# A change to a kernel

A Trainium2 kernel in raw Bass. Each change is traced through the code before it is run; then its result is given, and at the end why.

## The inputs

From the reference program:

~~~python
D_MODEL = 1024
BATCH = 1
SEQ = 512
DEPTH = 1
SSM_HEADDIM = 64
SSM_HEADS = 16
SSM_INNER = SSM_HEADS * SSM_HEADDIM
SSM_GROUPS = 2
SSM_HPG = SSM_HEADS // SSM_GROUPS
SSM_STATE = 64
CONV_K = 4
CHUNK = 128
CONV_DIM = SSM_INNER + 2 * SSM_GROUPS * SSM_STATE
ATT_HEADS = 8
ATT_HEADDIM = 128
ATT_INNER = ATT_HEADS * ATT_HEADDIM
Q_BLOCK = 128
N_BRANCHES = 2
EPS = 1e-6
IN_SPLITS = (SSM_INNER, CONV_DIM, SSM_HEADS, ATT_INNER, ATT_INNER, ATT_INNER, ATT_INNER, ATT_HEADS, N_BRANCHES * D_MODEL)
IN_COLS = int(sum(IN_SPLITS))
DEPTH_2 = 2
N_A = DEPTH_2 // 2
N_B = DEPTH_2 - N_A
N_HEADS = 16
HEAD_DIM = D_MODEL // N_HEADS
CONV_W = 31
FFN_DIM = 2816
FFN_CONV_W = 3
PLE_DIM = 256
LN_EPS = 1e-5
DN_ALPHA = (2.0 * DEPTH_2) ** 0.25
DN_BETA = (8.0 * DEPTH_2) ** -0.25
_drawn_inputs = setup_inputs
def setup_inputs(seed=0):
    out = dict(first_inputs(seed))
    for name, value in second_inputs(seed + 1).items():
        if name != "x":
            out[name + "_2"] = value
    return out
def setup_inputs(seed=0):
    import zlib
    import numpy as np
    out = dict(_drawn_inputs(seed))
    spreads = {}
    factors = {'b_ada': 8.0,
     'norm_w': 4.372,
     'conv_b': 25.32,
     'd_skip': 200.0,
     'ssm_norm_w': 6.897,
     'b_gate': 29.973,
     'a_pw1_b_2': 8.0,
     'a_dw_b_2': 6.556,
     'a_ln_g_2': 75.281,
     'a_ln_b_2': 70.806,
     'a_pw2_b_2': 24.338,
     'ffn_conv_b_2': 8.0}
    for name, (base, spread) in spreads.items():
        noise = np.random.default_rng([zlib.crc32(name.encode()), seed]).standard_normal(out[name].shape)
        drawn = base * np.exp(spread * noise) if base else spread * noise
        out[name] = __import__('jax').numpy.asarray(drawn.astype(out[name].dtype))
    for name, factor in factors.items():
        out[name] = (out[name] * factor).astype(out[name].dtype)
    return out
~~~

## The kernel

This version passes the check below. Parts that the changes do not touch are left out, as marked.

~~~python
from contextlib import ExitStack
import numpy as np
import concourse.bass as bass
from concourse import mybir
F32 = mybir.dt.float32
F32R = mybir.dt.float32r
BF16 = mybir.dt.bfloat16
ACT = mybir.ActivationFunctionType
ALU = mybir.AluOpType
AX_X = mybir.AxisListType.X
P = 128
D = 1024
T = 512
# ... lines 14 to 77 left out
class Chain:
    def __init__(self, eng, sem):
        self.eng, self.sem, self.base, self.k = eng, sem, 0, 0
    def did(self, ins):
        ins.then_inc(self.sem, 1)
        self.k += 1
    def settle(self, but=0):
        self.eng.wait_ge(self.sem, self.base + self.k - but)
# ... lines 86 to 104 left out
def build(nc, w, w_ada, w_small, w_ple, p_t, x_t, par, out):
    with ExitStack() as ctx:
# ... lines 107 to 110 left out
        def sem(name):
            return ctx.enter_context(nc.semaphore(name))
# ... lines 113 to 122 left out
        HT = T // 2
        ACC = at("ACC", 188, [P, 2, 2, HT])
        S01 = at("S01", 188, [P, T])
        SQ = at("SQ", 192, [P, 2, T])
        VAR = at("VAR", 196, [P, 2, HT])
# ... lines 128 to 194 left out
        GX = small("GX", [P, KC])
        CSIL = small("CSIL", [P, KC])
        COLS = small("COLS", [P, 7])
        MEANC, ONEC, NEGC, EPS_LN, EPS_RMS, SGN, PAIRC = (COLS[:, i:i + 1] for i in range(7))
        STAT = small("STAT", [P, 3, NT * FOX_HEADS])
        TOK = small("TOK", [P, 3, NT, SSM_HEADS])
        EL = small("EL", [P, HPG, NT])
        AEXP = small("AEXP", [P, 1])
        CSX = small("CSX", [P, T], F32R)
        SEL = small("SEL", [P, 64], F32R)
        TRIR = small("TRIR", [P, P + 1], F32R)
        assert base + o * KB <= nc.sbuf_usable_end, (o, (nc.sbuf_usable_end - base) / KB)
        SWR = at("SWR", A + 84, [P, KC, SMALL])
        SWH = at("SWH", A + 86, [P, KC, SMALL], F32R)
        SWL = at("SWL", A + 88, [P, KC, SMALL], F32R)
        PS = ctx.enter_context(nc.psum_tensor("PS", [P, 8, T], F32))
        NB, MB = PS[:, 4, :], PS[:, 5, :]
        def col(name, i=0, n=1):
            return PAR[:, PCOL[name] + i:PCOL[name] + i + n]
        def dcol(name, i):
            if isinstance(i, int):
                return col(name, i)
            return PAR[:, bass.ds(i + PCOL[name], 1)]
        def rows(t, i, n):
            return t[:, i:i + n, :] if isinstance(i, int) else t[:, bass.ds(i, n), :]
        par_in, x_in, sw_in, c_ready = sem("par_in"), sem("x_in"), sem("sw_in"), sem("c_ready")
        ada_in = [sem(f"ada_in{k}") for k in range(KC)]
        const_ready = sem("const_ready")
        act_own, dve_own, pool_own = sem("act_own"), sem("dve_own"), sem("pool_own")
        raw_in = [sem("raw_in0"), sem("raw_in1")]
        w_hi, w_lo = sem("w_hi"), sem("w_lo")
        slot_done = sem("slot_done")
        tok_done = sem("tok_done")
        bank_free = sem("bank_free")
        sw_hi, sw_lo = sem("sw_hi"), sem("sw_lo")
        ada_sum, ada_ps, ada_ready = sem("ada_sum"), sem("ada_ps"), sem("ada_ready")
        sq_ready, sq_used, std_ready = sem("sq_ready"), sem("sq_used"), sem("std_ready")
        t_ready, hi_ready, h_ready = sem("t_ready"), sem("hi_ready"), sem("h_ready")
        sum_ready, mean_ready, cen_ready = sem("sum_ready"), sem("mean_ready"), sem("cen_ready")
        xc_ready = sem("xc_ready")
        dt_ps, dt_u, dt_e, dt_w, dt_l, dt_x, dt_d, dt_rows = (sem(s) for s in (
            "dt_ps", "dt_u", "dt_e", "dt_w", "dt_l", "dt_x", "dt_d", "dt_rows"))
        tok_ps, tok_ready, bt_ps, bt_ready, cb_ps, cb_ready = (sem(s) for s in (
            "tok_ps", "tok_ready", "bt_ps", "bt_ready", "cb_ps", "cb_ready"))
        xt_ps, xt_used, e_ps, e_exp, ce_ready, st_ps, st_ready = (sem(s) for s in (
            "xt_ps", "xt_used", "e_ps", "e_exp", "ce_ready", "st_ps", "st_ready"))
        seg_ps, seg_ready, seg_exp, mt_ready, y_ps, y_used = (sem(s) for s in (
            "seg_ps", "seg_ready", "seg_exp", "mt_ready", "y_ps", "y_used"))
        zs_ready, yz_ready = sem("zs_ready"), sem("yz_ready")
        sig_ready = sem("sig_ready")
        lg_ready, nm_ready, p_exp, pn_ready, tr_ready, pt_ready, pv_done, ot_ready = (sem(s) for s in (
            "lg_ready", "nm_ready", "p_exp", "pn_ready", "tr_ready", "pt_ready", "pv_done", "ot_ready"))
        za_ready, ya_ready, ya_hi, ya_lo = (sem(s) for s in ("za_ready", "ya_ready", "ya_hi", "ya_lo"))
        mg_ready, mg_hi, mg_lo = sem("mg_ready"), sem("mg_hi"), sem("mg_lo")
        hc_hi, hc_lo, dw_hi, dw_lo, dg_ready, cp_ps = (sem(s) for s in (
            "hc_hi", "hc_lo", "dw_hi", "dw_lo", "dg_ready", "cp_ps"))
        sele_ready = sem("sele_ready")
        cs_ready, csx_hi, csx_lo = sem("cs_ready"), sem("csx_hi"), sem("csx_lo")
        ple_in, ple_hi, ple_lo, pg_ready, pg_used = (sem(s) for s in (
            "ple_in", "ple_hi", "ple_lo", "pg_ready", "pg_used"))
        gc_ready, sl_ready, ff_hi, ff_lo = (sem(s) for s in ("gc_ready", "sl_ready", "ff_hi", "ff_lo"))
        tri_ready = sem("tri_ready")
        sz_ps, sz_exp, sp_ready, sp_hi, sp_lo = (sem(s) for s in (
            "sz_ps", "sz_exp", "sp_ready", "sp_hi", "sp_lo"))
        tri_done, a_ready, sb_pv = (sem(s) for s in ("tri_done", "a_ready", "sb_pv"))
        so_hi, so_lo = sem("so_hi"), sem("so_lo")
        qk_hi = sem("qk_hi")
        s01_ready, m0_ps, d_ready, lsq_ready, lsq_used = (sem(s) for s in (
# ... lines 263 to 268 stand in the diff
        N_X, N_SSM, N_FINAL, N_CONV = range(4)
        LN_OF = {N_CONV: 0}
        LN_AFTER = {"pw2": 0, "down0": 1, "wo": 2, "down1": 3}
        NP = KC // 2
        KH = 4
        def cols(h):
            return slice(h * HT, (h + 1) * HT)
        def pair(t, p, cc=slice(0, T)):
            return t[:, 2 * p:2 * p + 2, cc]
        def per_group(stage):
            return DOWN_S if stage.startswith("down") else 1
        def last_bank(stage):
            return 2 * ((GROUP0[stage] + COUNT[stage] // per_group(stage) - (per_group(stage) == 1)) % 2)
        SIG0, _n = {}, 0
        for s in ("ssm_out", "att_out", "pw1", "gate0", "gate1"):
            SIG0[s] = _n
            _n += COUNT[s]
        K_PART = [range(0), range(0, 4), range(4, 8), range(0)]
        GATE_LAG = 3
        def ple_bank(layer, j):
            return 2 * ((GROUP0[f"gate{layer}"] + 1) % 2) if j % 2 else 6
        SB_OFF = {0: 0, 1: T, 3: T + 3 * P, 2: 2 * T}
        SB_PARTS = (slice(T, SBC), slice(0, T))
        block = ctx.enter_context(nc.Block())
        @block.gpsimd
        def _(pool):
            own = Chain(pool, pool_own)
            own.did(nc.gpsimd.memset(IDENT[:], 0.0))
            own.did(nc.gpsimd.memset(IDB[:], 0.0))
            own.did(nc.gpsimd.memset(M_FOX[:], 0.0))
            own.did(nc.gpsimd.memset(M_SB[:], 0.0))
            own.did(nc.gpsimd.memset(M_SSM[:], 0.0))
            own.did(nc.gpsimd.memset(TRI[:], -1.0))
            own.did(nc.gpsimd.memset(CS[:], 0.0))
            for c, v in ((MEANC, 1.0 / D), (ONEC, 1.0), (NEGC, -1.0), (EPS_LN, LN_EPS), (EPS_RMS, RMS_EPS),
                         (PAIRC, 1.0 / (2 * P))):
                own.did(nc.gpsimd.memset(c, v))
            own.did(nc.gpsimd.memset(SGN[0:32], 1.0))
            own.settle()
            own.did(nc.gpsimd.memset(SGN[32:64], -1.0))
            own.settle()
            def select(t, op, fill, cm, step):
                nc.gpsimd.affine_select(out=t[:], in_=t[:], compare_op=op, fill=fill, base=0,
                                        pattern=[[step, P]], channel_multiplier=cm).then_inc(const_ready, 1)
            select(IDENT, ALU.not_equal, 1.0, 1, -1)
            select(IDB, ALU.not_equal, 1.0, 1, -1)
            select(M_FOX, ALU.is_ge, NEG, 1, -1)
            select(M_SB, ALU.is_gt, NEG, -1, 1)
            select(M_SSM, ALU.is_ge, NEG, -1, 1)
            select(TRI, ALU.is_ge, 0.0, 1, -1)
            for stage in ("pw2", "down0", "wo"):
                i = LN_AFTER[stage]
                for h in range(2):
                    for p in range(NP):
                        pool.wait_ge(lhi_ready, 2 * NP * i + NP * h + p + 1)
                        nc.gpsimd.tensor_tensor(pair(L, p, cols(h)), pair(X, p, cols(h)),
                                                pair(H, p, cols(h)).bitcast(F32), ALU.subtract).then_inc(ln_ready, 1)
        @block.sync
        def _(sp):
            sp.dma_start(PAR[:], par).then_inc(par_in, 16)
            sp.dma_start(X[:], x_t).then_inc(x_in, 16)
            sp.dma_start(SWR[:], w_small).then_inc(sw_in, 16)
            sp.wait_ge(ada_in[KC - 3], 16)
            for g in range(2):
                sp.dma_start(RAW[:, g], w[g]).then_inc(raw_in[g], 16)
            n = NSLOTS - 2
# ... lines 335 to 347 left out
        def _(pe):
# ... lines 349 to 410 left out
            def norm(n):
                for m in range(KC):
                    pe.wait_ge(sq_ready, KC * n + m + 1)
                    nc.tensor.matmul(NB, MEANC.to_broadcast([P, P]), TT[:, m % 2, :], start=m == 0,
                                     stop=m == KC - 1).then_inc(sq_used, 1)
            def mean(n):
                pe.wait_ge(sum_ready, LN_OF[n] + 1)
                nc.tensor.matmul(MB, MEANC.to_broadcast([P, P]), TT[:, 2, :], start=True,
                                 stop=True).then_inc(mean_ready, 1)
            def ln_shift(stage):
                pe.wait_ge(s01_ready, LN_AFTER[stage] + 1)
                nc.tensor.matmul(PS[:, 6, :], PAIRC.to_broadcast([P, P]), S01[:], start=True,
                                 stop=True).then_inc(m0_ps, 1)
            def ln_stats(stage, h):
                pe.wait_ge(st_acc, 2 * LN_AFTER[stage] + h + 1)
                nc.tensor.matmul(PS[:, 4 + h, :], MEANC.to_broadcast([P, P]), ACC[:, h].rearrange("p a t -> p (a t)"),
# ... lines 427 to 446 left out
            def first_slot(stage, after, units, stats_midway):
# ... lines 448 to 450 left out
                for h in range(2):
                    for k in range(KC):
                        if stats_midway and h == 0 and k == 2:
                            ln_stats(after, 1)
                        if k % 2 == 0:
                            pe.wait_ge(ln_ready, 2 * NP * LN_AFTER[after] + NP * h + k // 2 + 1)
# ... lines 457 to 529 left out
            def seg(h):
# ... lines 531 to 535 left out
                nc.tensor.matmul(ps, SEL[:, h:h + 1].to_broadcast([P, P]), CSX[:], start=True, stop=False)
                nc.tensor.matmul(ps, IDB[:], M_SSM[:].unsqueeze(1).to_broadcast([P, NT, P]), start=False,
# ... lines 538 to 570 left out
            def logits(i):
# ... lines 572 to 581 left out
                nc.tensor.matmul(ps[:, 0:n], SEL[:, 32 + h:33 + h].to_broadcast([P, P]), CSX[:, 0:n], start=False,
# ... lines 583 to 690 left out
            def tri(h):
# ... lines 692 to 694 left out
                for ex, ready in ((EXH[h % 2], sp_hi), (EXL[h % 2], sp_lo)):
                    pe.wait_ge(ready, 2 * h + 1)
                    for kc in (1, 2, 3, 0):
                        if kc == 0:
                            pe.wait_ge(ready, 2 * h + 2)
                        for jc in range(kc, NT):
                            o = SB_OFF[kc] + (jc - kc) * P
                            w = T - jc * P
                            lhs = TRIR[:, 0:P] if kc == jc else TRIR[:, P:P + 1].to_broadcast([P, P])
# ... lines 704 to 727 left out
        def _(act):
            own = Chain(act, act_own)
            a = nc.scalar.activation
            tables = nc.scalar.preload_act_table_set
# ... lines 732 to 748 left out
            def squares(n, src, ready=None):
                tables("sqrt_and_others")
# ... lines 751 to 757 left out
                a(TT[:, 2, :], NB, ACT.Sqrt, bias=EPS_LN if n in LN_OF else EPS_RMS).then_inc(std_ready, 1)
            def norm_hi(n, dst, hi, bias=None, func=ACT.Identity, ms=range(KC)):
                for m in ms:
                    act.wait_ge(t_ready, KC * n + m + 1)
                    if bias is None:
                        a(hi[:, m, :], dst[:, m, :], ACT.Copy).then_inc(hi_ready, 1)
                    else:
                        a(hi[:, m, :], dst[:, m, :], func, bias=bias(m))
                        a(dst[:, m, :], dst[:, m, :], func, bias=bias(m)).then_inc(hi_ready, 1)
# ... lines 767 to 770 left out
            a(AEXP[0:SSM_HEADS], PAR[0:SSM_HEADS, PCOL["a_log"]:PCOL["a_log"] + 1], ACT.Exp).then_inc(c_ready, 1)
# ... lines 772 to 778 left out
            for m in range(KC):
                act.wait_ge(t_ready, m + 1)
                a(H[:, m, :], XN[:, m, :], ACT.Identity, bias=ADAV[:, m:m + 1], scale=GX[:, m:m + 1])
                a(XN[:, m, :], XN[:, m, :], ACT.Identity, bias=ADAV[:, m:m + 1],
                  scale=GX[:, m:m + 1]).then_inc(hi_ready, 1)
# ... lines 784 to 789 left out
            tables("silu_and_others")
            slots("xbc", xbc, head=2, tail=1)
            act.wait_ge(dt_u, 2)
            a(SM[0:SMALL, 1, :], SM[0:SMALL, 1, :], ACT.Exp).then_inc(dt_e, 1)
            act.wait_ge(dt_w, 1)
            a(SM[0:SMALL, 3, :], SM[0:SMALL, 2, :], ACT.Ln).then_inc(dt_l, 1)
# ... lines 796 to 800 left out
            a(SM[0:SSM_HEADS, 1, :], SM[0:SSM_HEADS, 1, :], ACT.Exp).then_inc(dt_d, 1)
# ... lines 802 to 804 left out
            for r in range(HPG):
                act.wait_ge(e_ps, r + 1)
                a(EL[:, r, :], PS[:, 6 + r % 2, P - 1::P], ACT.Exp)
                a(CE[:, r, :], PS[:, 6 + r % 2, :], ACT.Exp).then_inc(e_exp, 1)
            def copy(stage, dst, m0, scale):
                def body(s, p):
                    evacuated(s, stage)
                    act.wait_ge(bank_free, s.val(1, GROUP0[stage]))
                    a(rows(dst, s.val(2, m0), 2), PS[:, 2 * p:2 * p + 2, :], ACT.Copy,
                      scale=scale).then_inc(bank_free, 1)
# ... lines 815 to 820 left out
            for h in range(SSM_HEADS):
# ... lines 822 to 826 left out
                a(MT[:, h % 2, :], MT[:, h % 2, :], ACT.Exp).then_inc(seg_exp, 1)
# ... lines 828 to 831 left out
            tables("silu_and_others")
# ... lines 833 to 835 left out
            def gates(stage, bias0, name):
                def body(s, p):
                    evacuated(s, stage)
                    a(TT[:, p, :], PS[:, 2 * p + 1, :], ACT.Sigmoid,
                      bias=dcol(name, s.val(1, bias0))).then_inc(sig_ready, 1)
# ... lines 841 to 863 left out
            tables("sigmoid_and_others")
            slots("ssm_out", gates("ssm_out", 0, "b_gate"))
            slots("v", v_copy("v", VTOK_F, 0), head=COUNT["v"])
            tables("exp_and_others")
# ... lines 868 to 891 left out
            for i in range(n + 2):
# ... lines 893 to 897 left out
                if i < n:
# ... lines 899 to 902 left out
                    a(TT[:, i % 4, 0:w_], PS[:, 4 + i % 2, 0:w_], ACT.Exp, bias=STAT[:, 0, i:i + 1],
# ... lines 904 to 906 left out
                if i % NT == 1 and i // NT >= GATE_LAG and i < n:
                    gated_hi(i // NT - GATE_LAG)
            gated_hi(FOX_HEADS - GATE_LAG)
            za(COUNT["za"] - 1)
            for m in range(FOX_HEADS - GATE_LAG + 1, FOX_HEADS):
                gated_hi(m)
            tables("sigmoid_and_others")
            def att_out(s, p):
                gates("att_out", KC, "b_gate")(s, p)
                act.wait_ge(mg_ready, s.val(1, 1))
                a(rows(MH, s.val(), 1), rows(P1, s.val(), 1), ACT.Copy).then_inc(mg_hi, 1)
            slots("att_out", att_out)
            slots("w_out", lambda s, p: None)
            act.wait_ge(bank_free, GROUP0["w_out"] + COUNT["w_out"])
            squares(N_FINAL, X)
            norm_hi(N_FINAL, X, H)
            def load_ple(layer):
                act.dma_start(PWR[:], w_ple[layer]).then_inc(ple_in, 16)
                act.dma_start(PR[:], p_t[layer]).then_inc(ple_in, 16)
            def split_ple_hi(layer):
                act.wait_ge(ple_in, 32 * (layer + 1))
                a(WPH[:], PWR[:], ACT.Copy)
                a(PPH[:], PR[:], ACT.Copy).then_inc(ple_hi, 1)
            tables("sigmoid_and_others")
            a(DW[:, 0, :], col("dw_w", 0, PE_TAPS * KC), ACT.Copy).then_inc(dw_hi, 1)
            def diagonals(s):
                p = s.odd()
                if not (isinstance(s.val(), int) and s.val() < 2):
                    act.wait_ge(cp_ps, s.val(1, -1))
                for part in range(2):
                    for k in range(PE_TAPS):
                        m = s.val(1, k * KC)
                        w_ = DW[:, part, m:m + 1] if isinstance(m, int) else DW[:, part, bass.ds(m, 1)]
                        ins = a(DG[:, p, part, k, :], IDENT[:], ACT.Identity, scale=w_.bitcast(F32))
                ins.then_inc(dg_ready, 1)
            def pw1(s, p):
                if isinstance(s.val(), int) and s.val() == 0:
                    act.wait_ge(dw_lo, 1)
                diagonals(s)
                gates("pw1", KC, "pw1_b")(s, p)
                act.wait_ge(bank_free, s.val(1, GROUP0["pw1"] + 1))
                q = s.odd()
                a(HCH[:, q:q + 1, :], rows(HC, s.val(), 1), ACT.Copy).then_inc(hc_hi, 1)
            slots("pw1", pw1, head=2)
            act.wait_ge(sum_ready, LN_OF[N_CONV] + 1)
            load_ple(0)
            squares(N_CONV, CV, (cen_ready, KC * LN_OF[N_CONV]))
            tables("silu_and_others")
            norm_hi(N_CONV, CV, YH, lambda m: col("ln_b", m), ACT.Silu)
            split_ple_hi(0)
            def ln_squares(stage, p):
                i = LN_AFTER[stage]
                if p == 0:
                    act.wait_ge(d_ready, 3 * i + 1)
                else:
                    act.wait_ge(bank_free, GROUP0[stage] + p + 1)
                    act.wait_ge(lsq_used, 3 * i + p)
                a(SQ[:], pair(X, p), ACT.Square).then_inc(lsq_ready, 1)
            def ln_half_squares(stage, h):
                i = LN_AFTER[stage]
                act.wait_ge(d_ready, 3 * i + 2 + h)
                if h == 0:
                    act.wait_ge(lsq_used, 3 * i + 3)
                a(SQ[:, :, cols(h)], pair(X, NP - 1, cols(h)), ACT.Square).then_inc(lsq_ready, 1)
            def ln_std(stage, h):
                n = 2 * LN_AFTER[stage] + h + 1
# ... lines 973 to 979 stand in the diff
                    own.did(a(X[:, m, cols(h)], X[:, m, cols(h)], ACT.Identity, bias=b(m), scale=g(m)))
                own.settle()
                a(pair(H, p, cols(h)), pair(X, p, cols(h)), ACT.Copy).then_inc(lhi_ready, 1)
            def mixed(stage, ahead=lambda: None):
                g0 = SLOT0[stage]
                split_hi(Step(0), 1, g0 + 1)
                split_hi(Step(0), 1, g0 + 2)
                ln_squares(stage, 0)
                split_hi(Step(0), 1, g0 + 3)
                ahead()
# ... lines 990 to 996 stand in the diff
            def feed_forward(layer, mix):
                def ple(j):
                    act.wait_ge(pg_ready, KC // 2 * layer + j + 1)
                    b = ple_bank(layer, j)
                    a(PO[:, 2 * j:2 * j + 2, :], PS[:, b:b + 2, :], ACT.Copy).then_inc(pg_used, 1)
                mg, mb = (lambda m: col("mix_g", KC * layer + m)), (lambda m: col("mix_b", KC * layer + m))
                ln_out(mix, 0, 0, mg, mb)
                ln_half_squares(mix, 1)
                ln_out(mix, 0, 1, mg, mb)
                ple(0)
                ln_out(mix, 0, 2, mg, mb)
                ple(1)
                ln_std(mix, 1)
                ln_out(mix, 0, 3, mg, mb)
                split_hi(Step(0), 1, SLOT0[f"gate{layer}"] + 1)
                ln_out(mix, 1, 0, mg, mb)
                ple(2)
                ln_out(mix, 1, 1, mg, mb)
                ple(3)
                ln_out(mix, 1, 2, mg, mb)
                ln_out(mix, 1, 3, mg, mb)
                gate = f"gate{layer}"
                def gate_body(s, p):
                    evacuated(s, gate)
                    act.wait_ge(bank_free, s.val(1, GROUP0[gate]))
                    a(TT[:, 0:2, :], PS[:, 2 * p:2 * p + 2, :], ACT.Sigmoid).then_inc(sig_ready, 1)
                tables("sigmoid_and_others")
                slots(gate, gate_body, head=COUNT[gate], split_first=False)
                up = f"up{layer}"
                def up_body(s, p):
                    act.wait_ge(gc_ready, s.val(1, FC * layer + 1))
                    a(TT[:, p, :], TT[:, 3, :], ACT.Silu).then_inc(sl_ready, 1)
                    act.wait_ge(bank_free, s.val(1, GROUP0[up] + 1))
                    a(rows(FH, s.val(), 1), TT[:, 3:4, :], ACT.Copy).then_inc(ff_hi, 1)
                tables("silu_and_others")
                slots(up, up_body)
                down = f"down{layer}"
                g0 = SLOT0[down]
                for n in range(DOWN_S + 1):
                    split_hi(Step(0), 1, g0 + n + 1)
                ln_squares(down, 0)
                for n in range(DOWN_S + 1, 2 * DOWN_S + 1):
                    split_hi(Step(0), 1, g0 + n + 1)
                ln_squares(down, 1)
                for n in range(2 * DOWN_S + 1, 3 * DOWN_S + 1):
# ... lines 1042 to 1048 stand in the diff
            feed_forward(0, "pw2")
            og, ob = (lambda m: col("out_g", m)), (lambda m: col("out_b", m))
            ln_out("down0", 0, 0, og, ob)
            ln_half_squares("down0", 1)
            ln_out("down0", 0, 1, og, ob)
            ln_out("down0", 0, 2, og, ob)
            ln_std("down0", 1)
            ln_out("down0", 0, 3, og, ob)
            split_hi(Step(0), 1, SLOT0["q1"] + 1)
            for p in range(NP):
                ln_out("down0", 1, p, og, ob)
            def q1_hi(s, p):
                evacuated(s, "q1")
                for u in range(2):
                    for half in range(2):
                        ins = a(QHH[64 * half:64 * half + 64, 4 * s.first + u:4 * s.first + 4:2, :],
                                PS[64 * u:64 * u + 64, 2 * p:2 * p + 2, :], ACT.Copy, scale=float(SB_DIM ** -0.5))
                ins.then_inc(qk_hi, 1)
            def k1_hi(s, p):
                evacuated(s, "k1")
                for u in range(2):
                    ins = a(KS[64 * u:64 * u + 64, 4 * s.first + u:4 * s.first + 4:2, :],
                            PS[64 * u:64 * u + 64, 2 * p:2 * p + 2, :], ACT.Copy)
                ins.then_inc(qk_hi, 1)
            slots("q1", q1_hi, head=COUNT["q1"], split_first=False)
            slots("k1", k1_hi, head=COUNT["k1"])
            act.wait_ge(bank_free, GROUP0["v1"])
            slots("v1", v_copy("v1", VTOK, V_GROUPS), head=COUNT["v1"])
            tables("natural_log_exp_and_others")
            def weights(h):
                flat = PS[:, 4 * (h % 2):4 * (h % 2) + 3, :].rearrange("p b t -> p (b t)")[:, 0:SBC]
                act.wait_ge(tri_done, h + 1)
                a(EX[h % 3][:], flat, ACT.Exp).then_inc(a_ready, 1)
            def sb_out_hi(h):
                pb = (h % 2) * 64
                act.wait_ge(sb_pv, h + 1)
                a(SYH[pb:pb + 64, h // 2, :], PS[pb:pb + 64, 4 * (h % 2) + 3, :], ACT.Copy).then_inc(so_hi, 1)
            for i in range(SB_HEADS + 2):
                if i < SB_HEADS:
                    ex = EX[i % 3]
                    flat = PS[:, 4 * (i % 2):4 * (i % 2) + 3, :].rearrange("p b t -> p (b t)")[:, 0:SBC]
                    act.wait_ge(sz_ps, i + 1)
                    if i >= 3:
                        act.wait_ge(sb_pv, i - 2)
                    own.did(a(ex[:], flat, ACT.Exp))
                    own.settle()
                    for cc in SB_PARTS:
                        a(ex[:, cc], ex[:, cc], ACT.Ln, bias=1.0).then_inc(sz_exp, 1)
                if 1 <= i <= SB_HEADS:
                    weights(i - 1)
                if i >= 2:
                    sb_out_hi(i - 2)
            act.wait_ge(so_lo, SB_HEADS)
            load_ple(1)
            mixed("wo", lambda: split_ple_hi(1))
            feed_forward(1, "wo")
            def finished(h, p):
                act.wait_ge(lt_ready, 2 * NP * LN_AFTER["down1"] + NP * h + p + 1)
                for m in (2 * p, 2 * p + 1):
                    a(X[:, m, cols(h)], X[:, m, cols(h)], ACT.Identity, bias=col("out_b", KC + m),
                      scale=col("out_g", KC + m)).then_inc(out_ready, 1)
            finished(0, 0)
            ln_half_squares("down1", 1)
            finished(0, 1)
            finished(0, 2)
            ln_std("down1", 1)
# ... lines 1115 to 1118 left out
        def _(dve):
# ... lines 1120 to 1122 left out
            def split_lo(s, mul, g):
# ... lines 1124 to 1127 left out
                v.tensor_tensor(WL[:, p], RAW[:, p], WH[:, p].bitcast(F32), ALU.subtract).then_inc(w_lo, 1)
# ... lines 1129 to 1140 left out
            def norm_out(n, src, dst, g, hi=None, lo=None, ms=range(KC)):
                if 0 in ms:
                    dve.wait_ge(std_ready, n + 1)
                    own.did(v.reciprocal(acc, acc))
                    own.settle()
                def low(m):
                    dve.wait_ge(hi_ready, KC * n + m + 1)
                    v.tensor_tensor(lo[:, m, :], dst[:, m, :], hi[:, m, :].bitcast(F32),
                                    ALU.subtract).then_inc(h_ready, 1)
# ... lines 1150 to 1156 left out
            def center(n, src):
                dve.wait_ge(mean_ready, LN_OF[n] + 1)
                for m in range(KC):
                    v.tensor_tensor(src[:, m, :], src[:, m, :], MB, ALU.subtract).then_inc(cen_ready, 1)
# ... lines 1161 to 1166 left out
            v.tensor_tensor(SWL[:], SWR[:], SWH[:].bitcast(F32), ALU.subtract).then_inc(sw_lo, 1)
            for k in range(KC):
                if k == 4:
                    dve.wait_ge(std_ready, N_X + 1)
                    own.did(v.reciprocal(acc, acc))
                    own.settle()
# ... lines 1173 to 1179 left out
                own.settle()
# ... lines 1181 to 1195 left out
            own.settle()
            own.did(v.tensor_scalar(GX[:], ADAV[:, KC:2 * KC], 1.0, None, ALU.add))
            modulation(0)
            own.settle()
            v.tensor_tensor(GX[:], GX[:], col("norm_w", 0, KC), ALU.mult).then_inc(ada_ready, 1)
            for m in range(KC):
                dve.wait_ge(hi_ready, m + 1)
                v.tensor_tensor(L[:, m, :], XN[:, m, :], H[:, m, :].bitcast(F32), ALU.subtract).then_inc(h_ready, 1)
# ... lines 1204 to 1206 left out
            for g in range(SSM_GROUPS):
                ins = v.tensor_copy(SELE[:, :, g * 64:g * 64 + 64], sel[:, g, :].unsqueeze(2).to_broadcast([P, HPG, 64]))
            ins.then_inc(sele_ready, 1)
            def xbc(s, p):
                evacuated(s, "xbc")
                for tap in range(CONV_K):
# ... lines 1213 to 1227 left out
                    if tap < CONV_K - 1:
                        own.settle()
# ... lines 1230 to 1244 left out
            own.settle()
            own.did(v.reciprocal(T0, T0))
            own.did(v.tensor_tensor(T1, T1, E, ALU.mult))
            own.settle()
            own.did(v.tensor_tensor(T0, T0, E, ALU.mult))
            dve.wait_ge(dt_l, 1)
            own.settle()
            own.did(v.tensor_tensor(T0, T0, LN1, ALU.mult))
            own.settle()
            own.did(v.tensor_tensor(T0, T0, T1, ALU.add))
            own.settle()
            own.did(v.scalar_tensor_tensor(LN1, U, 0.0, T0, ALU.max, ALU.add))
            own.settle()
            S = slice(0, SSM_HEADS)
            own.did(v.tensor_scalar(T2[S], LN1[S], AEXP[S], -1.0, ALU.mult, ALU.mult))
            own.settle()
            for c in range(NT):
                cc = slice(c * P, (c + 1) * P)
                own.did(v.tensor_tensor_scan(CS[S, cc], ONEC[S].to_broadcast([SSM_HEADS, P]), T2[S, cc], 0.0, ALU.mult,
                                             ALU.add))
            Fr = slice(32, 32 + FOX_HEADS)
            v.tensor_tensor_scan(CS[Fr, :], ONEC[Fr].to_broadcast([FOX_HEADS, T]), SM[Fr, 3, :], 0.0, ALU.mult,
                                 ALU.add).then_inc(cs_ready, 1)
            own.settle()
            cs = CS[S, :].rearrange("h (c t) -> h c t", c=NT)
            v.tensor_tensor(SM[S, 1, :].rearrange("h (c t) -> h c t", c=NT),
                            cs[:, :, P - 1:P].to_broadcast([SSM_HEADS, NT, P]), cs, ALU.subtract).then_inc(dt_x, 1)
            dve.wait_ge(csx_hi, 1)
            v.tensor_tensor(CSX[64:P], CS[0:64], CSX[0:64].bitcast(F32), ALU.subtract).then_inc(csx_lo, 1)
# ... lines 1274 to 1279 left out
            for i in range(2 * NT):
# ... lines 1281 to 1285 left out
                def scaled(dst, which):
                    return v.tensor_tensor(dst[:, c, fs].rearrange("p (h d) -> p h d", d=SSM_P), ps,
                                           TOK[:, which, c, hs].unsqueeze(2).to_broadcast([P, 8, SSM_P]), ALU.mult)
# ... lines 1289 to 1296 left out
            for c in range(NT - 1):
# ... lines 1298 to 1300 left out
                else:
                    own.did(v.tensor_tensor(ST[:, c, :].rearrange("p (r d) -> p r d", d=SSM_P),
                                            ST[:, c - 1, :].rearrange("p (r d) -> p r d", d=SSM_P),
                                            EL[:, :, c:c + 1].to_broadcast([P, HPG, SSM_P]), ALU.mult))
                    own.settle()
                    v.tensor_tensor(ST[:, c, :], ST[:, c, :], PS[:, 5, :], ALU.add).then_inc(st_ready, 1)
                dve.wait_ge(st_ready, c + 1)
            def seg(h):
# ... lines 1309 to 1311 left out
                v.tensor_tensor(MT[:, h % 2, :].rearrange("p (c t) -> p c t", c=NT),
                                PS[:, 6 + h % 2, :].rearrange("p (c t) -> p c t", c=NT),
                                TOK[:, 0, :, h:h + 1].to_broadcast([P, NT, P]), ALU.subtract).then_inc(seg_ready, 1)
# ... lines 1315 to 1355 left out
            def gated_lo(m):
                dve.wait_ge(ya_hi, m + 1)
                v.tensor_tensor(YLA[:, m, :], QK[:, m, :], YH[:, m, :].bitcast(F32), ALU.subtract).then_inc(ya_lo, 1)
# ... lines 1359 to 1361 left out
            def half_lo(g, half):
# ... lines 1363 to 1365 left out
                ins = v.tensor_tensor(WL[:, g % 2, u], RAW[:, g % 2, u], WH[:, g % 2, u].bitcast(F32), ALU.subtract)
                if half:
                    ins.then_inc(w_lo, 1)
            for i in range(n + 1):
                if i % KC in (3, 4) and i < n:
                    half_lo(SLOT0["za"] + i // KC + 1, i % KC - 3)
                if i < n:
# ... lines 1373 to 1375 left out
                    own.settle()
                    v.tensor_scalar(STAT[:, 0, i:i + 1], STAT[:, 2, i:i + 1], -1.0, None, ALU.mult).then_inc(nm_ready, 1)
                if i:
# ... lines 1379 to 1382 left out
                    own.did(v.reciprocal(STAT[:, 2, j:j + 1], STAT[:, 1, j:j + 1]))
                    own.settle()
# ... lines 1385 to 1403 left out
            def att_out(s, p):
# ... lines 1405 to 1412 left out
                v.tensor_tensor(rows(ML, s.val(), 1), p1, rows(MH, s.val(), 1).bitcast(F32),
                                ALU.subtract).then_inc(mg_lo, 1)
# ... lines 1415 to 1427 left out
            v.tensor_tensor(DW[:, 1, :], col("dw_w", 0, PE_TAPS * KC), DW[:, 0, :].bitcast(F32),
                            ALU.subtract).then_inc(dw_lo, 1)
            own.did(v.memset(acc, 0.0))
            def taps_added(s, ahead, between=None):
# ... lines 1432 to 1437 left out
                own.settle()
                own.did(v.tensor_tensor(TT[:, 2:3, :], TT[:, 2:3, :], cv, ALU.add))
            def pw1(s, p):
# ... lines 1441 to 1448 left out
                for n, k in enumerate(range(PE_TAPS, DW_K)):
# ... lines 1450 to 1455 left out
                    else:
                        own.settle(1)
                        own.did(v.scalar_tensor_tensor(dst, src, w_, dst, ALU.mult, ALU.add))
                    if n == 2:
                        dve.wait_ge(hc_hi, s.val(1, 1))
                        v.tensor_tensor(HCL[:, q:q + 1, :], hc, HCH[:, q:q + 1, :].bitcast(F32),
                                        ALU.subtract).then_inc(hc_lo, 1)
                own.settle()
                both = lambda: own.did(v.tensor_tensor(cv, cv, CVB[:], ALU.add))
                if isinstance(s.val(), int) and s.val() == 0:
                    both()
                    own.settle()
                    own.did(v.memset(acc, 0.0))
                    own.settle()
# ... lines 1470 to 1473 left out
            own.settle()
            taps_added(Step(KC - 1), 0)
            own.settle()
# ... lines 1477 to 1481 left out
            def split_ple_lo(layer):
                dve.wait_ge(ple_hi, layer + 1)
                own.did(v.tensor_tensor(WPL[:], PWR[:], WPH[:].bitcast(F32), ALU.subtract))
                v.tensor_tensor(PPL[:], PR[:], PPH[:].bitcast(F32), ALU.subtract).then_inc(ple_lo, 1)
            split_ple_lo(0)
            def ln_front(stage, first=1.0, ahead=lambda: None):
                i, per, g0, b0 = LN_AFTER[stage], per_group(stage), SLOT0[stage], GROUP0[stage]
                shift = PS[:, 6, :].unsqueeze(1).to_broadcast([P, 2, T])
# ... lines 1490 to 1503 left out
                def squared(p, start=False):
# ... lines 1505 to 1510 left out
                    own.did(v.tensor_tensor(squares, squares, s0, ALU.add))
                    own.settle()
                    v.tensor_tensor(squares, squares, s1, ALU.add).then_inc(lsq_used, 1)
                own.settle()
                splits(0, per)
                dve.wait_ge(slot_done, g0 + per)
                group(0)
                v.tensor_tensor(S01[:], X[:, 0, :], X[:, 1, :], ALU.add).then_inc(s01_ready, 1)
                splits(per, per + 1)
                dve.wait_ge(m0_ps, i + 1)
                v.tensor_tensor(pair(X, 0), pair(X, 0), shift, ALU.subtract).then_inc(d_ready, 1)
                for p in range(1, NP):
                    if first != 1.0:
                        own.did(v.scalar_tensor_tensor(pair(X, p), pair(X, p), first, shift, ALU.mult, ALU.subtract))
                    else:
                        own.did(v.tensor_tensor(pair(X, p), pair(X, p), shift, ALU.subtract))
                splits(per + 1, 2 * per)
                own.settle()
                dve.wait_ge(slot_done, g0 + 2 * per)
                group(1)
                own.did(v.tensor_tensor(sums, halves(X[:, 2, :]), halves(X[:, 3, :]), ALU.add))
                splits(2 * per, 2 * per + 1)
                squared(0, start=True)
                ahead()
                squared(1)
                splits(2 * per + 1, 3 * per)
                dve.wait_ge(slot_done, g0 + 3 * per)
                group(2)
                for m in (4, 5):
                    own.settle()
                    own.did(v.tensor_tensor(sums, sums, halves(X[:, m, :]), ALU.add))
                splits(3 * per, 3 * per + 1)
                squared(2)
                if per > 1:
                    splits(3 * per + 1, 4 * per - 1)
                    dve.wait_ge(slot_done, g0 + 4 * per - 1)
                    group(3)
                    splits(4 * per - 1, 4 * per)
            def ln_half(stage, h):
                i, per = LN_AFTER[stage], per_group(stage)
                x, acc_ = pair(X, NP - 1, cols(h)), ACC[:, h, 0, :]
                if h == 0:
                    dve.wait_ge(half_done, i + 1)
                else:
                    dve.wait_ge(slot_done, SLOT0[stage] + COUNT[stage])
                own.settle()
                v.tensor_tensor(x, x, PS[:, last_bank(stage) + h, :].rearrange("p (u t) -> p u t", u=2),
                                ALU.add).then_inc(d_ready, 1)
                dve.wait_ge(d_ready, 3 * i + 2 + h)
                ins = v.tensor_tensor(acc_, acc_, X[:, 2 * NP - 2, cols(h)], ALU.add)
                if h:
                    ins.then_inc(bank_free, 1)
                    dve.wait_ge(bank_free, GROUP0[stage] + COUNT[stage] // per + (per > 1))
                else:
                    own.did(ins)
                    own.settle()
                own.did(v.tensor_tensor(acc_, acc_, X[:, 2 * NP - 1, cols(h)], ALU.add))
            def ln_half_sums(stage, h):
                i, acc_ = LN_AFTER[stage], ACC[:, h, 1, :]
                dve.wait_ge(lsq_ready, 5 * i + 4 + h)
                dve.wait_ge(lsq_used, 3 * i + 3)
                own.did(v.tensor_tensor(acc_, acc_, SQ[:, 0, cols(h)], ALU.add))
                own.settle()
                v.tensor_tensor(acc_, acc_, SQ[:, 1, cols(h)], ALU.add).then_inc(st_acc, 1)
            def ln_var(stage, h):
                dve.wait_ge(shift_sq, 2 * LN_AFTER[stage] + h + 1)
# ... lines 1577 to 1586 stand in the diff
                v.tensor_tensor(x, x, PS[:, 4 + h, HT:T].unsqueeze(1).to_broadcast([P, 2, HT]),
                                ALU.mult).then_inc(lt_ready, 1)
            def ln_back(stage):
                ln_half(stage, 0)
# ... lines 1591 to 1597 stand in the diff
                ln_scale(0, 1)
                ln_half_sums(stage, 1)
                ln_center(0, 2)
                ln_scale(0, 2)
                ln_center(0, 3)
# ... lines 1603 to 1609 stand in the diff
                    ln_scale(1, p)
            ln_front("pw2")
            def feed_forward(layer, mix):
                ln_back(mix)
                gate = f"gate{layer}"
                def gate_body(s, p):
                    dve.wait_ge(sig_ready, s.val(1, SIG0[gate] + 1))
                    dve.wait_ge(pg_used, s.val(1, COUNT[gate] * layer + 1))
                    own.did(v.tensor_tensor(TT[:, 0:2, :], TT[:, 0:2, :], rows(PO, s.val(2), 2), ALU.mult))
                    own.settle()
                    x = rows(X, s.val(2), 2)
                    free(s, gate, v.scalar_tensor_tensor(x, x, ALPHA, TT[:, 0:2, :], ALU.mult, ALU.add))
                slots(gate, gate_body, per=1, head=COUNT[gate])
                up = f"up{layer}"
                def up_body(s, p):
                    evacuated(s, up)
                    gate_ps = PS[:, 2 * p + 1:2 * p + 2, :]
                    c = TT[:, 3:4, :]
                    if not (isinstance(s.val(), int) and s.val(1, layer) == 0):
                        dve.wait_ge(ff_lo, s.val(1, FC * layer))
                    for d in range(FCONV_K):
                        w_ = dcol("fconv_w", s.val(1, (layer * FCONV_K + FCONV_K - 1 - d) * FC))
                        if d == 0:
                            own.did(v.tensor_scalar(c, gate_ps, w_, dcol("fconv_b", s.val(1, layer * FC)), ALU.mult,
                                                    ALU.add))
                            own.settle()
                        else:
                            ins = v.scalar_tensor_tensor(c[:, :, d:T], gate_ps[:, :, 0:T - d], w_, c[:, :, d:T],
                                                         ALU.mult, ALU.add)
                            if d == FCONV_K - 1:
                                ins.then_inc(gc_ready, 1)
                            else:
                                own.did(ins)
                                own.settle()
                    dve.wait_ge(sl_ready, s.val(1, FC * layer + 1))
                    free(s, up, v.tensor_tensor(c, TT[:, p:p + 1, :], PS[:, 2 * p:2 * p + 1, :], ALU.mult))
                    dve.wait_ge(ff_hi, s.val(1, FC * layer + 1))
                    v.tensor_tensor(rows(FL, s.val(), 1), c, rows(FH, s.val(), 1).bitcast(F32),
                                    ALU.subtract).then_inc(ff_lo, 1)
                slots(up, up_body, per=FCONV_K - 1, head=1)
                ln_front(f"down{layer}")
            feed_forward(0, "pw2")
            ln_back("down0")
            def q1_lo(s, p):
                dve.wait_ge(qk_hi, s.first + 1)
                for u in range(2):
                    r = slice(64 * u, 64 * u + 64)
                    ins = v.scalar_tensor_tensor(QL[r, 2 * s.first:2 * s.first + 2, :], PS[r, 2 * p:2 * p + 2, :],
                                                 float(SB_DIM ** -0.5),
                                                 QHH[r, 4 * s.first + u:4 * s.first + 4:2, :].bitcast(F32),
                                                 ALU.mult, ALU.subtract)
                free(s, "q1", ins)
            def k1_lo(s, p):
                dve.wait_ge(qk_hi, COUNT["q1"] + s.first + 1)
                for u in range(2):
                    r, other = slice(64 * u, 64 * u + 64), slice(64 - 64 * u, 128 - 64 * u)
                    hs = slice(4 * s.first + u, 4 * s.first + 4, 2)
                    ins = v.tensor_tensor(KS[other, hs, :], PS[r, 2 * p:2 * p + 2, :], KS[r, hs, :].bitcast(F32),
                                          ALU.subtract)
                free(s, "k1", ins)
            slots("q1", q1_lo, head=COUNT["q1"])
            slots("k1", k1_lo, head=COUNT["k1"])
            slots("v1", lambda s, p: None)
            for i in range(SB_HEADS + 2):
                if i < SB_HEADS:
                    flat = PS[:, 4 * (i % 2):4 * (i % 2) + 3, :].rearrange("p b t -> p (b t)")[:, 0:SBC]
# ... lines 1676 to 1684 left out
                    for n, cc in enumerate(SB_PARTS):
                        dve.wait_ge(sp_hi, 2 * i + n + 1)
                        v.tensor_tensor(EXL[i % 2][:, cc], ex[:, cc], EXH[i % 2][:, cc].bitcast(F32),
                                        ALU.subtract).then_inc(sp_lo, 1)
                if i >= 2:
# ... lines 1690 to 1692 left out
                    v.tensor_tensor(SYL[pb:pb + 64, h // 2, :], PS[pb:pb + 64, 4 * (h % 2) + 3, :],
                                    SYH[pb:pb + 64, h // 2, :].bitcast(F32), ALU.subtract).then_inc(so_lo, 1)
# ... lines 1695 to 1706 left out
    both = lambda a, b: [(_unit(a, j), _unit(b, j)) for j in range(a.shape[1] // P)]
# ... lines 1708 to 1765 left out
~~~

## The check

Each version is built for the chip and then run in the instruction-level simulator with its race detector on. The run must end, and the outputs must be finite and agree with the reference within bounds. A version can fail by a data race, a semaphore race, a deadlock, NaN or inf, wrong values, a read of memory that it has not written, or a refusal by the build. The simulator fills memory that was never written with NaN and refuses most reads of bytes that still belong to an earlier tile.

## Change 1, to the kernel above

~~~diff
--- before.py
+++ after.py
@@ -263,6 +263,7 @@
             "s01_ready", "m0_ps", "d_ready", "lsq_ready", "lsq_used"))
         half_done, st_acc, lst_ps, shift_sq, var_ready, lstd_ready = (sem(s) for s in (
             "half_done", "st_acc", "lst_ps", "shift_sq", "var_ready", "lstd_ready"))
+        first_cen = sem("first_cen")
         lt_ready, lhi_ready, ln_ready = sem("lt_ready"), sem("lhi_ready"), sem("ln_ready")
         out_ready, out_done = sem("out_ready"), sem("out_done")
         ADA_PARTS = (1, 0, 2)
@@ -973,7 +974,10 @@
                 act.wait_ge(lst_ps, n)
                 a(VAR[:, h], PS[:, 4 + h, 0:HT], ACT.Square).then_inc(shift_sq, 1)
                 act.wait_ge(var_ready, n)
-                a(VAR[:, h], VAR[:, h], ACT.Sqrt, bias=EPS_LN).then_inc(lstd_ready, 1)
+                own.did(a(VAR[:, h], VAR[:, h], ACT.Ln, bias=EPS_LN))
+                own.settle()
+                act.wait_ge(first_cen, 2 * LN_AFTER[stage] + h + 1)
+                a(PS[:, 4 + h, HT:T], VAR[:, h], ACT.Exp, scale=-0.5).then_inc(lstd_ready, 1)
             def ln_out(stage, h, p, g, b):
                 act.wait_ge(lt_ready, 2 * NP * LN_AFTER[stage] + NP * h + p + 1)
                 for m in (2 * p, 2 * p + 1):
@@ -990,7 +994,7 @@
                 ln_squares(stage, 1)
                 ln_squares(stage, 2)
                 split_hi(Step(0), 1, g0 + 4)
-                tables("sqrt_and_others")
+                tables("natural_log_exp_and_others")
                 ln_half_squares(stage, 0)
                 ln_std(stage, 0)
             mixed("pw2")
@@ -1042,7 +1046,7 @@
                     split_hi(Step(0), 1, g0 + n + 1)
                 ln_squares(down, 2)
                 split_hi(Step(0), 1, g0 + 3 * DOWN_S + 2)
-                tables("sqrt_and_others")
+                tables("natural_log_exp_and_others")
                 split_hi(Step(0), 1, g0 + 4 * DOWN_S)
                 ln_half_squares(down, 0)
                 ln_std(down, 0)
@@ -1577,10 +1581,13 @@
                 v.tensor_tensor(VAR[:, h], PS[:, 4 + h, HT:T], VAR[:, h], ALU.subtract).then_inc(var_ready, 1)
             def ln_center(h, p):
                 x = pair(X, p, cols(h))
-                own.did(v.tensor_tensor(x, x, PS[:, 4 + h, 0:HT].unsqueeze(1).to_broadcast([P, 2, HT]), ALU.subtract))
-            def ln_recip(stage, h):
+                ins = v.tensor_tensor(x, x, PS[:, 4 + h, 0:HT].unsqueeze(1).to_broadcast([P, 2, HT]), ALU.subtract)
+                if p == 0:
+                    ins.then_inc(first_cen, 1)
+                else:
+                    own.did(ins)
+            def ln_rstd(stage, h):
                 dve.wait_ge(lstd_ready, 2 * LN_AFTER[stage] + h + 1)
-                own.did(v.reciprocal(PS[:, 4 + h, HT:T], VAR[:, h]))
             def ln_scale(h, p):
                 x = pair(X, p, cols(h))
                 own.settle()
@@ -1591,7 +1598,7 @@
                 ln_half_sums(stage, 0)
                 ln_var(stage, 0)
                 ln_center(0, 0)
-                ln_recip(stage, 0)
+                ln_rstd(stage, 0)
                 ln_scale(0, 0)
                 ln_half(stage, 1)
                 ln_center(0, 1)
@@ -1603,7 +1610,7 @@
                 ln_scale(0, 3)
                 ln_var(stage, 1)
                 ln_center(1, 0)
-                ln_recip(stage, 1)
+                ln_rstd(stage, 1)
                 ln_scale(1, 0)
                 for p in range(1, NP):
                     ln_center(1, p)
~~~

### Trace

1. The diff, in order.
 - A new semaphore `first_cen`.
 - ACT `ln_std`: Sqrt of `VAR[:, h]` in place becomes Ln in place on the `own` chain, a settle, a wait on `first_cen`, then Exp with scale -0.5 into `PS[:, 4 + h, HT:T]`, which increments `lstd_ready`.
 - `mixed` and the down part of `feed_forward`: `sqrt_and_others` becomes `natural_log_exp_and_others`.
 - DVE `ln_center`: for p == 0 the increment goes to `first_cen` instead of `own`.
 - `ln_recip` becomes `ln_rstd`, a wait only; the reciprocal into PSUM is gone.
 - `ln_back`: both calls renamed.

2. Semaphore space. The printed names come to about 130, with eight `ada_in` among them, and one is added. The Trainium skill's overview gives 256 per NeuronCore, of which some are reserved; the name likely fits.

3. Count of `first_cen`. Increment: `ins.then_inc(first_cen, 1)` when p == 0. `ln_back` calls `ln_center(0, 0)` once and `ln_center(1, 0)` once; the closing loop starts at p = 1, and the calls `ln_center(0, 1)` to `(0, 3)` take the `own` branch. The waits are `2 * LN_AFTER[stage] + h + 1`: pw2 1 and 2, down0 3 and 4, wo 5 and 6, down1 7 and 8. DVE runs the stages in the order pw2, down0, wo, down1, if the left-out tail calls `ln_back` for the last two as the passing code must. The values agree. Only DVE increments it, nothing clears it.

4. Can a wait be met early by a later increment? Increment 2 comes from `ln_center(1, 0)`. Before it DVE passes `ln_rstd(stage, 0)`, whose `lstd_ready` increment follows ACT's wait for `first_cen` 1. The next half's increment therefore always follows the previous wait.

5. Is there a cycle? For pw2, h = 0: ACT issues Square (`shift_sq` = 1) and waits `var_ready` 1. DVE waits `shift_sq` 1, runs `ln_var`, then `ln_center(0, 0)`, and only afterwards waits `lstd_ready` 1. ACT runs Ln, settles on its own increment, finds `first_cen` 1, runs Exp and releases DVE. For h = 1, ACT stands in `ln_std(mix, 1)` ahead of `ln_out(mix, 0, 3)`. DVE issues `ln_scale(0, 3)`, `ln_var(stage, 1)` and `ln_center(1, 0)` before `ln_rstd(stage, 1)`; none of these printed calls needs `lhi_ready` for half 0, pair 3. For down1, h = 1, the waits are `first_cen` 8 and `lstd_ready` 8 in the same order. No cycle appears.

6. Bank conflict on bank 4 + h. ACT now writes HT:T of a bank whose 0:HT half DVE reads in every `ln_center`. Different columns of one bank still collide, says the Trainium skill's PSUM page. Before ACT's Exp the latest DVE accesses to that bank are `ln_var` (closed by `var_ready`) and `ln_center(h, 0)` (closed by `first_cen`). After the latter, DVE goes straight into `dve.wait_ge(lstd_ready, ...)`, so `ln_scale(h, 0)` and the `ln_center(h, 1)` after it come behind the completed Exp. Between `ln_center(0, 0)` and `ln_rstd(stage, 0)` no DVE instruction stands; the same holds for h = 1. While ACT writes bank 5, other DVE readers of bank 5 would have to come from half 1, and they all follow `ln_rstd(stage, 1)`.

7. PE on these banks. The matmul of `ln_stats(stage, h)` writes bank 4 + h, and ACT's Exp lies behind `lst_ps` n. For half 0, PE writes bank 5 in `ln_stats(after, 1)`, another bank. Can a later PE write in bank 4 meet the Exp? The last readers in the bank remain the DVE center and scale instructions, as before, and the Exp precedes `ln_scale(h, 0)` through `lstd_ready`. Any PE write ordered after those DVE reads is ordered after the Exp. The guards themselves are partly left out, but their target is unmoved.

8. Read after write on X. `ln_scale(h, 0)` opens with `own.settle()`, which no longer counts `ln_center(h, 0)`. Does the scale read a stale pair 0? The VectorE page says program order alone does not make a same-engine read-after-write safe. The chain here is center complete, `first_cen`, ACT wait, Exp complete, `lstd_ready`, DVE wait, scale. That closes it with full completion. For p = 1 to 3 `own.did(ins)` remains and the settle covers it. The removed reciprocal needed `own` for its PSUM result; that result now arrives under `lstd_ready`.

9. VAR. Ln reads the `ln_var` output behind `var_ready` and writes in place. Exp reads it after `own.did` plus `own.settle()`, so the ACT pipeline hazard is closed. DVE no longer reads VAR after `ln_var`. VAR shares its 188 to 198 KB neighbourhood with other tiles, but the Exp is VAR's last reader and DVE work on later tiles follows `lstd_ready`. ACT's own chain is already used in `ln_out` after the slot loops, so its base is handled there.

10. Legality. ScalarE may write PSUM with a 4-byte dtype; `PS` is F32, 256 columns within one bank. `EPS_LN` is a `[P, 1]` operand set by GpSimd and used with Sqrt before. The scale -0.5 is an immediate.

11. Tables. The set with both exp and ln is the one loaded. Do Square, Identity and Copy work in it? The ScalarE page calls cheap functions filler in every set, without naming Square. In the passing code, `mixed("wo", ...)` runs `ln_squares` right after the attention block under that same set, so Square was already used there. The next sets, sigmoid before the gates and silu before up, are loaded explicitly. No Sqrt remains in this region.

12. Values. exp(-0.5 · ln(var + eps)) is 1/sqrt(var + eps), and `ln_scale` multiplies by it. A non-positive argument would have harmed Sqrt and the reciprocal as well. Errors in Ln are halved and become relative errors of the result; even 165 ULP in Exp is about 2e-5. The bounds are not printed, but this is small.

13. Weighing. The riskiest access is ACT's Exp write into bank 4 + h beside DVE's center reads. `act.wait_ge(first_cen, ...)` closes the front, and `dve.wait_ge(lstd_ready, ...)` closes the back as well as the missing `own` increment. No fault is found; a small doubt stays with the left-out lines and the tolerance. The forecast is a pass.

Verdict before the run: it passes the check (chance of passing: 91 in 100).

### Result

The version passed the check. It also gave the right result on a Trainium2 chip.

## Why change 1 passed

A near version failed with a data race:

~~~text
PsumBankConflict: PSUM bank conflict (core 0): Activation WRITE(PS) and the earlier DVE READ(PS) both use PSUM bank 4, partitions 0-31, and nothing orders them: the earlier instruction is DVE instruction #710 and engine Activation is only synchronized with DVE instructions through #709.
Prior Instruction I-11176 : DVE TensorTensor out=[dt.float32@X_49_set:[[4096, 128], [512, 2], [1, 256]]] in=[dt.float32@X_49_set:[[4096, 128], [512, 2], [1, 256]], dt.float32@PS_set+2048:[[4096, 128], [0, 2], [1, 256]]] op=AluOpType.subtract  update:S[dve_own]++1
[cut]
~~~

From that version to this one:

~~~diff
--- before.py
+++ after.py
@@ -264,4 +264,5 @@
         half_done, st_acc, lst_ps, shift_sq, var_ready, lstd_ready = (sem(s) for s in (
             "half_done", "st_acc", "lst_ps", "shift_sq", "var_ready", "lstd_ready"))
+        first_cen = sem("first_cen")
         lt_ready, lhi_ready, ln_ready = sem("lt_ready"), sem("lhi_ready"), sem("ln_ready")
         out_ready, out_done = sem("out_ready"), sem("out_done")
@@ -976,4 +977,5 @@
                 own.did(a(VAR[:, h], VAR[:, h], ACT.Ln, bias=EPS_LN))
                 own.settle()
+                act.wait_ge(first_cen, 2 * LN_AFTER[stage] + h + 1)
                 a(PS[:, 4 + h, HT:T], VAR[:, h], ACT.Exp, scale=-0.5).then_inc(lstd_ready, 1)
             def ln_out(stage, h, p, g, b):
@@ -1580,5 +1582,9 @@
             def ln_center(h, p):
                 x = pair(X, p, cols(h))
-                own.did(v.tensor_tensor(x, x, PS[:, 4 + h, 0:HT].unsqueeze(1).to_broadcast([P, 2, HT]), ALU.subtract))
+                ins = v.tensor_tensor(x, x, PS[:, 4 + h, 0:HT].unsqueeze(1).to_broadcast([P, 2, HT]), ALU.subtract)
+                if p == 0:
+                    ins.then_inc(first_cen, 1)
+                else:
+                    own.did(ins)
             def ln_rstd(stage, h):
                 dve.wait_ge(lstd_ready, 2 * LN_AFTER[stage] + h + 1)
~~~

The change moves the reciprocal standard deviation to ACT: `a(PS[:, 4 + h, HT:T], VAR[:, h], ACT.Exp, scale=-0.5)` writes the columns of bank 4 + h into which DVE's `v.reciprocal` wrote before. Just before it, DVE issues `ln_center(h, 0)`, which reads `PS[:, 4 + h, 0:HT]`. The columns differ but the bank is the same, and the Trainium skill's PSUM page says two engines collide by bank and quadrant, not by address.

In the near version ACT had waited for `var_ready`, an increment on the instruction before the center, so likely #709. The center, #710, incremented only `dve_own`. The message shows it: a subtract reading at element 2048, which is 4 × 512 and so bank 4, 256 columns broadcast over 2, against ACT's write.

Here the p == 0 center increments `first_cen`, and `act.wait_ge(first_cen, 2 * LN_AFTER[stage] + h + 1)` stands before Exp. The far side is held by `lstd_ready`: DVE issues nothing after that center until Exp completes. The same chain replaces the lost `own` count ahead of `ln_scale(h, 0)`. In the original kernel, center and `v.reciprocal` were both DVE, so no second engine wrote the bank there.

The trace in hindsight. The forecast was right. Step 6 decided it, with step 8 for the read of X; steps 3 to 5 give the counts 1 to 8 and no cycle. The semaphore count in step 2 recounts to 130, and 165 ULP is about 2e-5. Steps resting on left-out lines: 3 (the later `ln_back` calls), 7 (the PE guards) and 9 (`own`'s base). Step 12 rested on unprinted bounds. The result settles the tolerance and the `own` base for this run's inputs. The chip run agrees on values; the near version's collision on a chip is not run.

To carry over. When a PSUM result moves from one engine to another, list every access of the old engine to that bank since the last semaphore the new engine waits on, including reads of other columns. Each that shares a quadrant with the new write must be completed before it or wait for it.
